# A change to a kernel

A Trainium2 kernel in Tile. Each change is traced through the code before it is run; then its result is given, and at the end why.

## The inputs

From the reference program:

~~~python
D_MODEL = 1024
BATCH = 1
SEQ = 512
DEPTH = 1
HEAD_DIM = 64
N_Q_HEADS = 16
N_KV_HEADS = 4
GROUP = N_Q_HEADS // N_KV_HEADS
ATTN_WIDTH = N_Q_HEADS * HEAD_DIM
KV_WIDTH = N_KV_HEADS * HEAD_DIM
WINDOW = 128
BLOCK = 128
CONV_CH = D_MODEL
CONV_WIDTH = 31
D_FF = 4 * D_MODEL
N_BUCKETS = 32
MAX_DISTANCE = 128
EPS = 1e-6
NEG = -1e30
Q_END = ATTN_WIDTH
K_END = Q_END + KV_WIDTH
V_END = K_END + KV_WIDTH
GLU_END = V_END + 2 * CONV_CH
IN_WIDTH = GLU_END + 2 * D_MODEL
kernel_name = "hybrid_swa_sink_conformer_gated_block"
_drawn_inputs = setup_inputs
def setup_inputs(seed: int = 0) -> dict:
    key = jax.random.key(seed)
    ks = jax.random.split(key, 20)
    f32 = jnp.float32
    def nrm(k, shape, scale):
        return jax.random.normal(k, shape, f32) * scale
    L = DEPTH
    return {
        "x": nrm(ks[0], (BATCH, SEQ, D_MODEL), 1.0),
        "norm_mix_g": 1.0 + nrm(ks[1], (L, D_MODEL), 0.02),
        "w_in": nrm(ks[2], (L, D_MODEL, IN_WIDTH), D_MODEL ** -0.5),
        "q_norm_g": 1.0 + nrm(ks[3], (L, HEAD_DIM), 0.02),
        "k_norm_g": 1.0 + nrm(ks[4], (L, HEAD_DIM), 0.02),
        "attn_sinks": nrm(ks[5], (L, N_Q_HEADS), 0.5),
        "rel_bias": nrm(ks[6], (N_BUCKETS, N_Q_HEADS), 0.5),
        "w_attn_o": nrm(ks[7], (L, ATTN_WIDTH, D_MODEL), ATTN_WIDTH ** -0.5),
        "w_dw": nrm(ks[8], (L, CONV_WIDTH, CONV_CH), CONV_WIDTH ** -0.5),
        "b_dw": nrm(ks[9], (L, CONV_CH), 0.02),
        "conv_ln_g": 1.0 + nrm(ks[10], (L, CONV_CH), 0.02),
        "conv_ln_b": nrm(ks[11], (L, CONV_CH), 0.02),
        "w_conv_out": nrm(ks[12], (L, CONV_CH, D_MODEL), CONV_CH ** -0.5),
        "w_out": nrm(ks[13], (L, D_MODEL, D_MODEL), D_MODEL ** -0.5),
        "norm_mlp_g": 1.0 + nrm(ks[14], (L, D_MODEL), 0.02),
        "w_ff1": nrm(ks[15], (L, D_MODEL, D_FF), D_MODEL ** -0.5),
        "w_ff2": nrm(ks[16], (L, D_FF, D_MODEL), D_FF ** -0.5),
    }
def setup_inputs(seed=0):
    import zlib
    import numpy as np
    out = dict(_drawn_inputs(seed))
    spreads = {}
    factors = {'norm_mix_g': 6.096,
     'q_norm_g': 8.0,
     'k_norm_g': 8.0,
     'attn_sinks': 41.795,
     'b_dw': 14.329,
     'conv_ln_g': 29.256,
     'conv_ln_b': 28.194,
     'norm_mlp_g': 8.787}
    for name, (base, spread) in spreads.items():
        noise = np.random.default_rng([zlib.crc32(name.encode()), seed]).standard_normal(out[name].shape)
        drawn = base * np.exp(spread * noise) if base else spread * noise
        out[name] = __import__('jax').numpy.asarray(drawn.astype(out[name].dtype))
    for name, factor in factors.items():
        out[name] = (out[name] * factor).astype(out[name].dtype)
    return out
~~~

## The kernel

This version passes the check below. Parts that the changes do not touch are left out, as marked.

~~~python
from contextlib import ExitStack
import concourse.bass as bass
import concourse.tile as tile
from concourse import mybir
from concourse.masks import make_identity
from concourse._compat import with_exitstack
F32 = mybir.dt.float32
F32R = mybir.dt.float32r
I32 = mybir.dt.int32
AF = mybir.ActivationFunctionType
ALU = mybir.AluOpType
AX = mybir.AxisListType
# ... lines 13 to 16 left out
NT = 4
D = 1024
KD = 8
HD = 64
# ... lines 21 to 70 left out
):
    nc = tc.nc
    ve, se, ge, pe = nc.vector, nc.scalar, nc.gpsimd, nc.tensor
# ... lines 74 to 80 left out
    sm = ctx.enter_context(tc.tile_pool(name="sm", bufs=2))
# ... lines 82 to 88 left out
    ge.memset(ones, 1.0 / D)
# ... lines 90 to 94 left out
    def rsqrt(ms, w, tag):
# ... lines 96 to 98 left out
        ve.tensor_scalar(out=yi, in0=ms.bitcast(I32), scalar1=1, scalar2=None, op0=ALU.logical_shift_right)
        ve.tensor_scalar(out=yi, in0=yi, scalar1=-1.0, scalar2=RSQRT_MAGIC, op0=ALU.mult, op1=ALU.add)
        for _ in range(3):
            ve.tensor_tensor(out=a, in0=y, in1=y, op=ALU.mult)
            ve.scalar_tensor_tensor(out=a, in0=a, scalar=-0.5, in1=ms, op0=ALU.mult, op1=ALU.mult)
            ve.scalar_tensor_tensor(out=y, in0=a, scalar=1.5, in1=y, op0=ALU.add, op1=ALU.mult)
        return y
    eps_ln = whole_lines(keep, P, LINE // 4, "eps_ln")
    epsc = eps_ln[:, 0:1]
    ge.memset(epsc, EPS)
    def rsqrt_root(y, ms, w, tag):
        a = sm.tile([P, w], F32, name=f"a_{tag}", tag=f"a{w}")
        ve.reciprocal(y, y)
        ve.tensor_tensor(out=a, in0=y, in1=y, op=ALU.mult)
        ve.scalar_tensor_tensor(out=a, in0=a, scalar=-0.5, in1=ms, op0=ALU.mult, op1=ALU.mult)
        ve.scalar_tensor_tensor(out=y, in0=a, scalar=1.5, in1=y, op0=ALU.add, op1=ALU.mult)
        return y
    def rsqrt_pool(ss, n, w, tag):
        ms = sm.tile([P, w], F32, name=f"ms_{tag}", tag=f"ms{w}")
# ... lines 118 to 120 left out
        ge.tensor_scalar(out=ms, in0=ss, scalar1=1.0 / n, scalar2=EPS, op0=ALU.mult, op1=ALU.add)
        ge.tensor_scalar(out=yi, in0=ms.bitcast(I32), scalar1=-0.5, scalar2=RSQRT_MAGIC, op0=ALU.mult, op1=ALU.add)
        for _ in range(3):
            ge.tensor_tensor(out=a, in0=y, in1=y, op=ALU.mult)
            ge.tensor_tensor(out=a, in0=a, in1=ms, op=ALU.mult)
            ge.tensor_scalar(out=a, in0=a, scalar1=-0.5, scalar2=1.5, op0=ALU.mult, op1=ALU.add)
            ge.tensor_tensor(out=y, in0=a, in1=y, op=ALU.mult)
        return y
    def mean_eps(ss, n, w, tag):
        ms = sm.tile([P, w], F32, name=f"ms_{tag}", tag=f"ms{w}")
        ve.tensor_scalar(out=ms, in0=ss, scalar1=1.0 / n, scalar2=EPS, op0=ALU.mult, op1=ALU.add)
        return ms
# ... lines 133 to 138 left out
    def stationary_tiles(w, c0, n_tiles, name, lo_eng=None):
        for ch in range(n_tiles // 2):
# ... lines 141 to 147 left out
            for j in range(2):
                yield split(raw[:, :, j * P:(j + 1) * P], [P, KD, P], f"{name}_{ch}_{j}", lo_eng or ge)
    def moving_pieces(w, r0, nk, c0, width, name, lo_eng=None):
        kk = 1024 // width
        for ch in range(nk // (2 * kk)):
# ... lines 153 to 159 left out
            for j in range(2):
                yield split(raw[:, j * kk:(j + 1) * kk, :], [P, kk, width], f"{name}_{ch}_{j}", lo_eng or ge)
# ... lines 162 to 170 left out
    def transpose_split(ps_pool, src, dst_h, dst_l, t, tag, pt="tr"):
        for half in range(2):
            tp = ps_pool.tile([P, 4, P], F32, name=f"tp_{tag}_{half}", tag=pt)
            for j in range(4):
                k = half * 4 + j
                pe.transpose(tp[:, j, :], src[half][:, j * P:(j + 1) * P], ident)
            hs = dst_h[:, half * 4:half * 4 + 4, t * P:(t + 1) * P]
            se.copy(hs, tp)
            ve.tensor_tensor(out=dst_l[:, half * 4:half * 4 + 4, t * P:(t + 1) * P],
# ... lines 180 to 191 left out
    def load_x(t):
        xt_t = keep.tile([P, D], F32, name=f"x_{t}", tag="at", bufs=4)
# ... lines 194 to 199 left out
    gmix = att.tile([P, D], F32, name="gmix", tag="pt", bufs=3)
# ... lines 201 to 209 left out
    rows = att.tile([P, D], F32, name="rows", tag="qraw", bufs=2)
# ... lines 211 to 233 left out
    def heads_raw(ps, raw, ss, t):
# ... lines 235 to 237 left out
        return lambda: ve.tensor_reduce(out=ss[:, 4 * t:4 * t + 4], in_=sq.rearrange("p (h d) -> p h d", d=HD),
                                        axis=AX.X, op=ALU.add)
# ... lines 240 to 246 left out
    def x_square(t, ss):
        us[t] = att.tile([P, D], F32, name=f"u_{t}", tag="pt", bufs=3)
        se.activation(us[t], xt[t], AF.Square, accum_out=ss)
        se.activation(root[t], ss, AF.Sqrt, scale=1.0 / D, bias=epsc)
    def x_scale(t, rs):
        ve.scalar_tensor_tensor(out=us[t], in0=xt[t], scalar=rs, in1=gmix, op0=ALU.mult, op1=ALU.mult)
    def x_trans(t):
        transpose_split(ps1, (us[t][:, 0:S], us[t][:, S:D]), uTh, uTl, t, f"u{t}")
# ... lines 255 to 280 left out
        ve.tensor_tensor(out=vv[:, t, :, HD:2 * HD], in0=pv, in1=vh.bitcast(F32), op=ALU.subtract)
# ... lines 282 to 286 left out
    roots = sm.tile([P, NT], F32, name="roots")
    root = [roots[:, t:t + 1] for t in range(NT)]
    events = []
    def at(pos, fn, *args):
        events.append((pos, len(events), fn, args))
# ... lines 292 to 304 left out
        ve.tensor_scalar(out=wcol[:, :, 0:CW], in0=wc_ps[:, :, 0:CW], scalar1=0.5, scalar2=None, op0=ALU.mult)
        ve.tensor_scalar(out=lnh, in0=wc_ps[:, :, CW + 1:CW + 3], scalar1=0.5, scalar2=None, op0=ALU.mult)
# ... lines 307 to 317 left out
    def k_norm():
        ve.scalar_tensor_tensor(out=gk, in0=gk, scalar=HD ** -0.5, in1=gq, op0=ALU.mult, op1=ALU.mult)
        ve.tensor_scalar(out=nsink, in0=nsink, scalar1=-1.0, scalar2=None, op0=ALU.mult)
        rk = rsqrt(mean_eps(ssk, HD, 16, "k"), 16, "k")
        ve.tensor_tensor(out=k3, in0=k3, in1=rep(rk, HD), op=ALU.mult)
        ve.tensor_tensor(out=k3, in0=k3, in1=gk.unsqueeze(1).to_broadcast([P, 16, HD]), op=ALU.mult)
# ... lines 324 to 328 left out
    def k_lo(j):
        ge.tensor_tensor(out=k2["l"][:, :, j, :], in0=k3, in1=k2["h"][:, :, j, :].bitcast(F32), op=ALU.subtract)
# ... lines 331 to 356 left out
    def load(ch):
        name, w, c0 = chunks[ch]
        if name == "q1":
# ... lines 360 to 374 left out
    def split_lo(u):
        ge.tensor_tensor(out=pieces[u][1], in0=piece_of(u), in1=pieces[u][0].bitcast(F32), op=ALU.subtract)
# ... lines 377 to 391 left out
    def T_tile(u, b, name, ah, al, evac, *args, late=0.2):
# ... lines 393 to 403 left out
        at(b + 4 + late, lambda: evac(cell["ps"], *args))
# ... lines 405 to 412 left out
    def glu_gate(ps, ct):
        h = hh[ct] = gpool.tile([P, PAD + S], F32, name=f"h_{ct}", tag="h", bufs=KD)
        ge.memset(h[:, 0:PAD], 0.0)
        se.activation(h[:, PAD:], ps, AF.Tanh, scale=0.5)
    def glu_value(ps, ct):
        h = hh[ct]
        ve.scalar_tensor_tensor(out=h[:, PAD:], in0=h[:, PAD:], scalar=1.0, in1=ps, op0=ALU.add, op1=ALU.mult)
# ... lines 420 to 438 left out
    def q_scale(g):
        q3 = state["qraw", g].rearrange("p t (h d) -> p (t h) d", d=HD)
        ge.tensor_tensor(out=q3, in0=q3, in1=rep(state["rq", g], HD), op=ALU.mult)
# ... lines 442 to 445 left out
    def q_lo(g):
        qs = qTs[g][0]
        ge.tensor_tensor(out=qs[:, :, 1, :], in0=state["qraw", g].rearrange("p t (h d) -> p (t h) d", d=HD),
# ... lines 449 to 464 left out
        se.activation(res[m], ps, AF.Tanh, scale=0.5)
# ... lines 466 to 492 left out
    for part in "h0 h1 q0 h2 q1 h3 q2 h4 h5 q3 h6 h7".split():
        (glu_tile if part[0] == "h" else q_group)(int(part[1]))
    for name, c0, pool, tag, res in (("ta", GLU_END, keep, "gate", ta), ("tc", GA_END, gpool, "kT", tcv)):
        at(b + 3.9, gate_tiles, name, pool, tag, res)
        for m in range(0, KD, 2):
            cw = chunk(f"{name}{m // 2}", w_in, c0 + P * m)
            for j in range(2):
                T_tile(use(cw, j, T_SHAPE, b, b + 4), b, f"{name}_{m + j}", u_h, u_l, gate, res, m + j,
                       late=3.3 if name == "tc" and m + j == 0 else 0.2)
                b += 4
    aTh = {}
    def wo_evac(ps, m):
        ve.scalar_tensor_tensor(out=ta[m], in0=ta[m], scalar=1.0, in1=ps, op0=ALU.add, op1=ALU.mult)
    def wc_evac(ps, m):
        ve.scalar_tensor_tensor(out=ps, in0=tcv[m], scalar=1.0, in1=ps, op0=ALU.add, op1=ALU.mult)
        ve.tensor_tensor(out=ta[m], in0=ta[m], in1=ps, op=ALU.add)
# ... lines 509 to 536 left out
    ring = [ch for ch in range(len(chunks)) if chunks[ch][0] != "q1"]
    for before, ch in zip(ring, ring[2:]):
        at(last_of[before], load, ch)
    W0 = b
    for i, ch in enumerate(ring[-2:]):
        at(last_of[ch], lambda i=i: open_block(i))
    at(0.2, load, [ch for ch in range(len(chunks)) if chunks[ch][0] == "q1"][0])
# ... lines 544 to 559 left out
    def score_max(g, t, hp):
        lo = P if t == 0 else 0
        s4, negm, _, _, sps = state[g, t]
        for j in range(2):
            h = 2 * hp + j
            ve.tensor_tensor_reduce(out=s4[:, h, lo:2 * P], in0=sps[hp][:, j, lo:], in1=biases[g][:, h, lo:],
                                    scale=-1.0, scalar=nsink[:, GRP * g + h:GRP * g + h + 1],
                                    op0=ALU.add, op1=ALU.min, accum_out=negm[:, h:h + 1])
# ... lines 568 to 575 left out
    def score_norm(g, t):
        lo = P if t == 0 else 0
        s4, _, _, r4, _ = state[g, t]
        ge.tensor_tensor(out=s4[:, :, lo:2 * P], in0=s4[:, :, lo:2 * P],
# ... lines 580 to 590 left out
        ve.tensor_tensor(out=pTl[:, kb, :], in0=state["tp", g, t, kb], in1=pTh[:, kb, :].bitcast(F32),
                         op=ALU.subtract)
# ... lines 593 to 603 left out
    def value_sum(g, t):
        if t == 0:
            attnT[g] = keep.tile([P, 2, S], F32, name=f"attnT_{g}", tag="at", bufs=4)
        op, osb = state["op", g, t], state["osb", g, t]
        for par in range(2):
            ve.tensor_tensor(out=attnT[g][par * HD:(par + 1) * HD, :, t * P:(t + 1) * P],
                             in0=op[0:HD, :, par, ::-1], in1=osb[:, :, par, ::-1], op=ALU.add)
# ... lines 611 to 633 left out
    def side_tap(ct, j):
# ... lines 635 to 638 left out
        else:
            tap = gpool.tile([P, S], F32, name=f"tap_{ct}_{j}", tag="tap", bufs=2)
            se.activation(tap, src, AF.Identity, scale=w)
            ge.tensor_tensor(out=side[ct], in0=side[ct], in1=tap, op=ALU.add)
    def conv_tap(ct, j):
# ... lines 644 to 647 left out
        else:
            ve.scalar_tensor_tensor(out=cps[ct], in0=src, scalar=w, in1=cps[ct], op0=ALU.mult, op1=ALU.add)
    def conv_end(ct):
        c, bias = cps[ct], wcol[:, ct, CW:CW + 1]
        ve.tensor_tensor(out=c, in0=side[ct], in1=c, op=ALU.add)
        if ct == 0:
            ve.tensor_scalar(out=csum, in0=c, scalar1=bias, scalar2=None, op0=ALU.add)
        else:
            ve.scalar_tensor_tensor(out=csum, in0=c, scalar=bias, in1=csum, op0=ALU.add, op1=ALU.add)
# ... lines 657 to 701 left out
        ve.tensor_tensor(out=aTh["l"][:, 2 * g:2 * g + 2, :], in0=attnT[g],
                         in1=aTh["t"][:, 2 * g:2 * g + 2, :].bitcast(F32), op=ALU.subtract)
# ... lines 704 to 714 left out
    def centre(ct):
# ... lines 716 to 718 left out
        else:
            ve.scalar_tensor_tensor(out=cc[ct], in0=cps[ct], scalar=wcol[:, ct, CW:CW + 1], in1=lnv["mu"],
                                    op0=ALU.add, op1=ALU.subtract)
# ... lines 722 to 728 left out
    def square_sum(ct):
        vs = lnv["vsum"][ct % 2]
        ve.tensor_tensor(out=vs, in0=vs, in1=lnv["sq", ct], op=ALU.add)
    def square_all():
        v0, v1 = lnv["vsum"]
        ve.tensor_tensor(out=v0, in0=v0, in1=v1, op=ALU.add)
    def var():
# ... lines 736 to 738 left out
        lnv["rv"] = rsqrt(mean_eps(var_ps, 1, NT, "ln"), NT, "ln")
# ... lines 740 to 744 left out
        lnv["rvb"] = rv_ps.rearrange("p t q -> p (t q)")
    def scale(ct):
        ve.tensor_tensor(out=cc[ct], in0=cc[ct], in1=lnv["rvb"], op=ALU.mult)
    def silu_in(ct):
        tz = lt(f"tz_{ct}")
        y = pool_of["mm"].tile([P, S], F32, name=f"y_{ct}", tag="ln")
        lnv["y", ct] = (tz, y)
        se.activation(tz, cc[ct], AF.Tanh, scale=lnh[:, ct, 0:1], bias=lnh[:, ct, 1:2])
        se.activation(y, cc[ct], AF.Identity, scale=wcol[:, ct, CW + 1:CW + 2], bias=wcol[:, ct, CW + 2:CW + 3])
    def silu(ct):
        tz, y = lnv["y", ct]
        ve.scalar_tensor_tensor(out=y, in0=tz, scalar=1.0, in1=y, op0=ALU.add, op1=ALU.mult)
    def silu_hi(ct):
        se.activation(lnv["sTh"][:, ct, :], lnv["y", ct][1], AF.Copy, scale=0.5)
    def silu_lo(ct):
        ve.scalar_tensor_tensor(out=lnv["sTl"][:, ct, :], in0=lnv["y", ct][1], scalar=0.5,
                                in1=lnv["sTh"][:, ct, :].bitcast(F32), op0=ALU.mult, op1=ALU.subtract)
    E += 2.5
    at(E + 1.1, mean)
    for i, ct in enumerate((6, 7, 0, 1, 2, 3, 4, 5)):
        at(E + 1.3 + 0.5 * i, centre, ct)
        at(E + 1.7 + 0.5 * i, square, ct)
        if ct < 6:
            at(E + 2.8 + 0.5 * i, square_sum, ct)
    at(E + 8.4, square_all)
    at(E + 8.9, var)
    at(E + 11.9, spread)
    for ct in range(KD):
        p = E + 11.95 + 1.35 * ct
        at(p, scale, ct)
        at(p + 0.5, silu_in, ct)
        at(p + 1.4, silu, ct)
        at(p + 2.4, silu_hi, ct)
        at(p + 3.0, silu_lo, ct)
    M0 = W0 + 28
    tl = {}
    def open_tail():
        p2.close()
        gp.close()
        pool = ctx.enter_context(tc.tile_pool(name="ff", bufs=1, reuse_waits="tile"))
        tl["pool"] = pool
        cx = pool.tile([P, 2, 4, 256], F32, name="cx1", tag="aOl")
        tl["cx"] = [cx[:, i] for i in range(2)]
        tl["u2"] = pool.tile([P, 2, D], F32, name="u2", tag="aOh")
        for t in range(NT):
            x1_t = pool.tile([P, D], F32, name=f"x1_{t}")
            nc.sync.dma_start(x1_t, x[t * P:(t + 1) * P, :])
            x1.append(x1_t)
        for n in "hl":
            tl["p" + n][1] = pool.tile([P, 2, S], F32R, name=f"piece{n}")
        gmlp = tl["gmlp"] = pool.tile([P, D], F32, name="gmlp", tag="aEh")
        tl["fsq"] = pool.tile([P, 2, S], F32, name="fsq", tag="aEl")
        pool.tile([P, 48], F32, name="shift")
        tl["xS"] = [pool.tile([P, 4, 4, 256], F32R, name=f"xS{n}") for n in "hl"]
        tl["xE"] = [pool.tile([P, 4, 256], F32R, name=f"xE{n}") for n in "hl"]
        tl["xO"] = [pool.tile([P, 4, S], F32R, name=f"xO{n}") for n in "hl"]
        tl["ssm"] = whole_lines(pool, P, NT * 2, "ssm").rearrange("p (t h) -> p t h", h=2)
        nc.sync.dma_start(gmlp, bc(norm_mlp_g[0], P))
    x1 = []
    def open_merge():
        tl["mS"] = [keep.tile([P, 4, 4, 256], F32R, name=f"mS{n}", tag="act", bufs=2) for n in "hl"]
        for n in "hl":
            tl["p" + n] = [None] * 4
    def open_early():
        tl["raw"] = [None] * 4
        for buf in (3, 2):
            tl["raw"][buf] = [keep.tile([P, 2, S], F32, name=f"block{buf}{h}", tag="at", bufs=4) for h in range(2)]
    def open_c():
        tl["ca"] = []
        for _ in range(2):
            c = keep.tile([P, 2, 4, 256], F32, name="ca", tag="gate", bufs=2)
            tl["ca"] += [c[:, i] for i in range(2)]
    at(WO + 3, open_early)
    at(WC + 0.1, open_merge)
    at(W0 + 0.9, open_tail)
    at(W0 + 20, open_c)
    banks = ["ln", "ln", "ln", "mm", "mm", "mm"]
    def bank(name):
        banks.append(banks.pop(0))
        return pool_of["mm"].tile([P, S], F32, name=name, tag=banks[-1])
# ... lines 825 to 835 stand in the diff
        tp = aux.tile([P, 4, P], F32, name=f"tp_m{t}{half}", tag="aux")
        for j in range(4):
            k = 4 * half + j
            pe.transpose(tp[:, j, :], us[t][:, k * P:(k + 1) * P], ident)
# ... lines 840 to 855 stand in the diff
    def homes(ph):
        w, x, y, z = 0, 1, 2, 3
        for _ in range(ph // 2):
            w, x, y, z = y, w, z, x
        return (w, x, y, z) if ph % 2 == 0 else (w, z, x, x)
    def home(ph, prod):
        if ph < 0:
            return {1: 0, 5: 0, 2: 1, 7: 1, 6: 2, 4: 2, 3: 3}[prod]
        return homes(ph)[{1: 0, 5: 0, 7: 1, 6: 1, 4: 1, 3: 2, 2: 3}[prod]]
    def block(ph, i, j):
        if ph < 0:
            return w_out[i * S:i * S + S, j * S:j * S + S].rearrange("(k p) c -> p k c", p=P)
        if ph % 2 == 0:
            c0 = ph // 2 * HID + j * S
            return w_ff1[i * S:i * S + S, c0:c0 + S].rearrange("(k p) c -> p k c", p=P)
        r0 = ph // 2 * HID + i * S
        return w_ff2[r0:r0 + S, j * S:j * S + S].rearrange("(k p) c -> p k c", p=P)
    def fetch(ph, buf, i, j, h):
        ks = slice(2 * h, 2 * h + 2)
        nc.sync.dma_start(tl["raw"][buf][h], block(ph, i, j)[:, ks, :])
    def fetch_add(ph, buf, i, j, h):
        ks = slice(2 * h, 2 * h + 2)
        ge.dma_start(tl["raw"][buf][h], block(ph, i, j)[:, ks, :], accum_op=ALU.add)
    def open_block(buf):
        raw = wp.tile([P, 4, S], F32, name=f"block{buf}", tag="raw", bufs=2)
        tl["raw"][buf] = [raw[:, 2 * h:2 * h + 2, :] for h in range(2)]
        for h in range(2):
            fetch(-1, buf, buf, 0, h)
# ... lines 884 to 892 stand in the diff
        (ge if n in POOL_LO else ve).tensor_tensor(out=tl["pl"][n % 4], in0=tl["raw"][buf][h],
                         in1=tl["ph"][n % 4].bitcast(F32), op=ALU.subtract)
    def operand(ph, prod):
        if ph < 0:
            return [v[:, {7: 0, 6: 1, 4: 1, 5: 2, 2: 2, 3: 3, 1: 3}[prod]] for v in tl["mS"]]
        x = "x" if ph % 2 == 0 else "a"
        if prod == 1:
            return tl[x + "E"]
        if prod in (2, 4):
            return [v[:, :, (prod // 4) * 256:(prod // 4) * 256 + 256] for v in tl[x + "O"]]
        return [v[:, :, {7: 0, 6: 1, 5: 2, 3: 3}[prod], :] for v in tl[x + "S"]]
    ROLE = {1: "x", 6: "x", 5: "x", 3: "x", 7: "y", 4: "y", 2: "z"}
    def products(ph, prod, n, h, t):
        (wh, wl), (ah, al) = (tl["ph"][n % 4], tl["pl"][n % 4]), operand(ph, prod)
        acc = acc_of(ph, prod, t)
        first = prod in (1, 7, 2) and h == 0
        for c in range(2):
            k = 2 * h + c
            if ph % 2 == 0:
                for q in range(2):
                    o, w = acc[:, 256 * q:256 * q + 256], slice((2 * t + q) * P, (2 * t + q) * P + P)
                    for i, (b, a) in enumerate(((wh, ah), (wh, al), (wl, ah))):
                        pe.matmul(o, b[:, c, w], a[:, k, :], start=(first and c + q + i == 0),
                                  stop=(k == 3 and i == 2), skip_group_check=True)
            else:
                w = slice(t * P, t * P + P)
                for i, (a, b) in enumerate(((ah, wh), (ah, wl), (al, wh))):
                    pe.matmul(acc, a[:, k, w], b[:, c, :], start=(first and c + i == 0),
                              stop=(k == 3 and i == 2), skip_group_check=True)
    def row_add(ph, half_t, half_n, prod, t, minus, store):
        n, cols = 2 * half_t + t, slice(half_n * S, half_n * S + S)
        ve.tensor_tensor(out=x1[n][:, cols], in0=x1[n][:, cols], in1=acc_of(ph, prod, t),
                         op=ALU.subtract if minus else ALU.add)
        if store and ph == PHASES - 1:
            nc.sync.dma_start(out[n * P:(n + 1) * P, cols], x1[n][:, cols])
    def c_half(i, t):
        return tl["ca"][i].rearrange("p (t q) c -> p t (q c)", t=2)[:, t, :]
    def c_copy(i, ph, prod, t):
        se.copy(c_half(i, t), acc_of(ph, prod, t))
    def c_add(i, ph, prod, t):
        ve.tensor_tensor(out=c_half(i, t), in0=c_half(i, t), in1=acc_of(ph, prod, t), op=ALU.add)
    def relu(i, scale):
        se.activation(tl["ca"][i], tl["ca"][i], AF.Relu, scale=scale)
    def relu_of(i, ph, prod, t, scale):
        se.activation(c_half(i, t), acc_of(ph, prod, t), AF.Relu, scale=scale)
    def square_of(i):
        se.activation(tl["ca"][i], tl["ca"][i], AF.Square)
    def a_part(x, prod):
        return operand({"m": -1, "x": 0, "a": 1}[x], prod)
    SRC = {1: 0, 2: 1, 4: 3, 7: 0, 5: 2, 6: 0, 3: 1}
    def op_hi(x, prod):
        se.activation(a_part(x, prod)[0], tl["c" + x][SRC[prod]], AF.Copy, scale=0.5 if x == "m" else 1.0)
    def op_lo(x, prod):
        hi, lo = a_part(x, prod)
        if x == "m":
            ve.scalar_tensor_tensor(out=lo, in0=tl["cm"][SRC[prod]], scalar=0.5, in1=hi.bitcast(F32),
                                    op0=ALU.mult, op1=ALU.subtract)
        else:
            ve.tensor_tensor(out=lo, in0=tl["c" + x][SRC[prod]], in1=hi.bitcast(F32), op=ALU.subtract)
    def op_sum(x, i):
        c11, c12, c21, c22 = tl["c" + x]
        if i == 3:
            ve.tensor_tensor(out=c11, in0=c11, in1=c21, op=ALU.subtract)
        elif i == 1:
            ve.tensor_tensor(out=c21, in0=c22, in1=c21, op=ALU.subtract)
        else:
            o, p_, q_ = (c11, c11, c22) if i == 2 else (c12, c12, c11)
            ve.scalar_tensor_tensor(out=o, in0=p_, scalar=-1.0, in1=q_, op0=ALU.mult, op1=ALU.subtract)
    def operands(x, p):
        for key, pos in p.items():
            if key[0] == "S":
                at(pos, op_sum, x, int(key[1]))
            else:
                at(pos, op_hi, x, int(key[1]))
                at(pos + 0.75, op_lo, x, int(key[1]))
    def open_x():
        cx = keep.tile([P, 2, 4, 256], F32, name="cx2", tag="act", bufs=2)
        tl["cx"] += [cx[:, i] for i in range(2)]
    def open_a(what):
        if what == "S":
            tl["aS"] = [keep.tile([P, 4, 4, 256], F32R, name=f"aS{n}", tag="act", bufs=2) for n in "hl"]
        else:
            w = 256 if what == "E" else S
            tl["a" + what] = [tl["pool"].tile([P, 4, w], F32R, name=f"a{what}{n}", tag=f"a{what}{n}") for n in "hl"]
    def open_banks():
        z, x, y = ([bank(f"ps_{role}{t}") for t in range(2)] for role in "zxy")
# ... lines 979 to 985 stand in the diff
    at(M0 - 0.8, open_x)
# ... lines 987 to 996 stand in the diff
        at(WO + 14 + h, fetch_add, -1, 2, 0, 1, h)
        at(WO + 24 + h, fetch_add, -1, 2, 1, 1, h)
    for j, prod in enumerate(ORDER[-1]):
# ... lines 1000 to 1010 stand in the diff
            elif prod == 2:
# ... lines 1012 to 1024 stand in the diff
        ff1 = ph % 2 == 0
        h11, ht, h22, h21 = homes(ph)
        if ff1:
            for h in range(2):
# ... lines 1029 to 1038 stand in the diff
                    at(m + 7.4 + 2 * h, fetch_add, ph, ht, 1, 0, h)
                at(q4 + 0.1, fetch, ph + 1, h21, 0, 1, h)
                at(q4 + 5, fetch_add, ph + 1, h21, 1, 1, h)
        elif ph + 1 < PHASES:
            for h in range(2):
                at(m + 7 + h, fetch, ph + 1, homes(ph - 1)[2], 0, 0, h)
        for j, prod in enumerate(order):
            p = m + 4 * j
            for h in range(2):
                n = 2 * (7 * ph + j) + h
                s, lo = p - 5.9 + 2 * h, 0.75
                if not ff1 and prod == 7:
                    s = m - 2.95 + 3 * h
                elif not ff1 and prod == 6:
                    s = p - 3.4 + 2 * h
                at(s, piece_hi, n, home(ph, prod), h)
                at(s + lo, piece_lo, n, home(ph, prod), h)
                for t in range(2):
                    at(p + 2 * h + t, products, ph, prod, n, h, t)
                d = s + 0.9
                if ff1:
                    if prod == 5:
                        at(d, fetch, ph + 1, h11, 0, 0, h)
                    elif prod == 4:
                        at(d, fetch, ph + 1, ht, 1, 0, h)
                elif prod == 1:
                    at(d, fetch_add, ph, h11, 0, 1, h)
                elif prod == 7:
                    at(d, fetch_add, ph, ht, 0, 0, h)
                elif prod == 6:
                    at(d, fetch_add, ph, ht, 1, 0, h)
                elif prod == 2:
                    at(d, fetch, ph, h21, 1, 1, h)
                elif ph + 1 < PHASES:
                    at(d, fetch, ph + 1, home(ph, prod), *{5: (0, 1), 4: (1, 1), 3: (1, 0)}[prod], h)
            for t in range(2):
                e = p + 3.1 + t
                if ff1:
                    if prod in (1, 7, 6):
                        at(e, c_copy, {1: 0, 7: 3, 6: 2}[prod], ph, prod, t)
                    elif prod == 3:
                        at(e, relu_of, 1, ph, prod, t, -1.0)
                    else:
                        at(e, c_add, {2: 0, 5: 3, 4: 2}[prod], ph, prod, t)
                else:
                    half_t, half_n, minus, store = {1: (0, 0, 0, 0), 7: (1, 1, 1, 0), 6: (1, 0, 0, 0), 2: (0, 0, 0, 1),
                                                    5: (1, 1, 1, 1), 4: (1, 0, 0, 1), 3: (0, 1, 1, 1)}[prod]
                    at(e, row_add, ph, half_t, half_n, prod, t, minus, store)
            if ff1 and prod in (2, 5, 4):
                i, scale = {2: (0, 1.0), 5: (3, -1.0), 4: (2, 1.0)}[prod]
                late = 7.6 if ph == 0 and prod == 2 else 0
                at(p + 4.9 + late, relu, i, scale)
                at(p + 5.5 + late, square_of, i)
            elif ff1 and prod == 3:
                at(p + 4.8, square_of, 1)
        if ff1:
            e = {prod: m + 4 * j + 4 for j, prod in enumerate(order)}
            operands("a", {"P1": m + (18.2 if ph else 20.5), "S3": e[4] + 2.2, "P7": e[4] + 2.9, "S2": e[4] + 4.4, "P6": e[4] + 5.1,
                           "P2": e[3] + 7.5, "S1": e[3] + 9.5, "P5": e[3] + 10.3, "P4": e[3] + 13.2,
                           "S4": e[3] + 16, "P3": e[3] + 17})
    with tc.manual_schedule(engines=START_ENGINES):
        se.activation(roots[:, 0:1], epsc, AF.Sqrt)
        x_square(0, ss0)
        x_scale(0, rsqrt_root(root[0], mean_eps(ss0, D, 1, "x0"), 1, "x0"))
        lo0 = hi_lo(kw, kw_raw, 0, se.copy, ge)
        lo0()
        load(0)
        x_trans(0)
        warm_up(FILL)
        lo1 = hi_lo(kw, kw_raw, 1, se.copy, ve)
        lo1()
        x_square(1, ss1)
        vlo0 = hi_lo(vw, vw_raw, 0, se.copy, ve)
        vlo1 = hi_lo(vw, vw_raw, 1, se.copy, ve)
        ksum = k_proj(0)
        x_scale(1, rsqrt_root(root[1], mean_eps(ss1, D, 1, "x1"), 1, "x1"))
        vlo0()
        vlo1()
        load(1)
        x_square(2, ss2[:, 0:1])
# ... lines 1119 to 1123 left out
        rs2 = rsqrt_root(roots[:, 2:4], mean_eps(ss2, D, 2, "x23"), 2, "x23")
# ... lines 1125 to 1155 left out
_OUT = (S, D)
# ... lines 1157 to 1165 left out
def kernel(**inputs):
# ... lines 1167 to 1181 left out
    return r.results[0]["out_0_dram"].reshape(1, S, D)
~~~

## The check

Each version is built for the chip and then run in the instruction-level simulator with its race detector on. The run must end, and the outputs must be finite and agree with the reference within bounds. A version can fail by a data race, a semaphore race, a deadlock, NaN or inf, wrong values, a read of memory that it has not written, or a refusal by the build. The simulator fills memory that was never written with NaN and refuses most reads of bytes that still belong to an earlier tile. Tile gives a tile its slot at its first write; tiles of one tag take their slots in the order in which the code first writes them, while other ready work may be reordered; a deadlock over slots is found when the kernel is built.

## Change 1, to the kernel above

~~~diff
--- before.py
+++ after.py
@@ -825,11 +825,13 @@
     def residual_square(t, half):
         se.activation(tl["fsq"][:, t % 2, :], x1[t][:, half * S:half * S + S], AF.Square,
                       accum_out=tl["ssm"][:, t, half:half + 1])
-    def x2_norm(t):
+    def x2_root(t):
         ss = tl["ssm"][:, t, 0:1]
         ve.tensor_tensor(out=ss, in0=ss, in1=tl["ssm"][:, t, 1:2], op=ALU.add)
         se.activation(root[t], ss, AF.Sqrt, scale=1.0 / D, bias=epsc)
-        rs = rsqrt_root(root[t], mean_eps(ss, D, 1, f"m{t}"), 1, f"m{t}")
+        tl["ms", t] = mean_eps(ss, D, 1, f"m{t}")
+    def x2_norm(t):
+        rs = rsqrt_root(root[t], tl["ms", t], 1, f"m{t}")
         us[t] = tl["u2"][:, t % 2, :]
         ve.scalar_tensor_tensor(out=us[t], in0=x1[t], scalar=rs, in1=tl["gmlp"], op0=ALU.mult, op1=ALU.mult)
     def x2_trans(t, half):
@@ -840,16 +842,16 @@
         tl["tp", t, half] = tp
     def x2_keep(t, half):
         se.copy(tl["cx"][2 * (t // 2) + half][:, :, (t % 2) * P:(t % 2) * P + P], tl["tp", t, half])
-    at(W0 + 8, lambda: se.activation(roots[:, 0:1], epsc, AF.Sqrt))
+    at(W0 - 6, lambda: se.activation(roots[:, 0:1], epsc, AF.Sqrt))
     for t in range(NT):
-        e = W0 + (19.1, 20.1, 27.1, 28.1)[t]
-        at(W0 + (7.1, 8.1, 23.1, 24.1)[t] + 0.6, residual_square, t, t // 2)
-        at(e + 0.6, residual_square, t, 1 - t // 2)
-        at(e + 1.2, x2_norm, t)
+        e, n = W0 + (18.1, 20.1, 26.1, 28.1)[t], W0 + (20.2, 22.3, 27.4, 29.5)[t]
+        at(W0 + (13.6, 14.6, 22.4, 24.4)[t], residual_square, t, t // 2)
+        at(e + 0.3, residual_square, t, 1 - t // 2)
+        at(e + 0.8, x2_root, t)
+        at(n, x2_norm, t)
         for half in range(2):
-            late = (1.2, 0.2, 0, 0)[t]
-            at(e + 3.6 + late + 0.2 * half, x2_trans, t, half)
-            at(e + 3.9 + late + 0.4 * half, x2_keep, t, half)
+            at(n + (2.1, 2.1, 2.5, 3.3)[t] + 0.2 * half, x2_trans, t, half)
+            at(n + (2.4, 2.4, 2.8, 3.4)[t] + 0.4 * half, x2_keep, t, half)
     PARTS, HID = 4, 1024
     PHASES = 2 * PARTS
     ORDER = [(1, 2, 7, 6, 5, 4, 3)] + [(1, 7, 6, 2, 5, 4, 3)] * (PHASES - 1) + [(1, 2, 6, 5, 3, 7, 4)]
@@ -884,9 +886,9 @@
     def open_pieces(i):
         for n in "hl":
             tl["p" + n][i] = wp.tile([P, 2, S], F32R, name=f"piece{n}{i}", tag="w" + n)
-    def block_sum(out, a, b, h):
+    def block_sum(out, a, b, h, eng=ve):
         o, a, b = (tl["raw"][i][h] for i in (out, a, b))
-        ve.tensor_tensor(out=o, in0=a, in1=b, op=ALU.add)
+        eng.tensor_tensor(out=o, in0=a, in1=b, op=ALU.add)
     def piece_hi(n, buf, h):
         se.copy(tl["ph"][n % 4], tl["raw"][buf][h])
     def piece_lo(n, buf, h):
@@ -979,7 +981,7 @@
         tl["banks"] = ({"x": x, "y": y, "z": z}, {"x": z, "y": y, "z": x})
     def acc_of(ph, prod, t):
         return tl["banks"][ph % 2][ROLE[prod]][t]
-    POOL_LO = {-14, -13, -12, -10, -9, -8, -7, -6, -5, -4, -3, -2, -1}
+    POOL_LO = {-14, -13, -12, -9, -7, -5, -4, -3, -2, -1, 0, 1, 2, 3}
     for i, p in ((2, -7.9), (3, -3.9), (0, 0.1)):
         at(W0 + p, open_pieces, i)
     at(W0 - 0.2, open_banks)
@@ -987,10 +989,10 @@
     at(M0 + 10, open_a, "E")
     at(M0 + 26, open_a, "O")
     at(M0 + 20, open_a, "S")
-    operands("x", {"P1": M0 - 3.4, "P2": M0 - 1.7, "S3": M0 + 4.6, "P7": M0 + 5.1, "S2": M0 + 6.6,
+    operands("x", {"P1": M0 - 3.4, "P2": M0 + 0.6, "S3": M0 + 4.6, "P7": M0 + 5.1, "S2": M0 + 6.6,
                    "P6": M0 + 7.3, "S1": M0 + 10, "P5": M0 + 11.5, "P4": M0 + 15.2, "S4": M0 + 18.6, "P3": M0 + 19.6})
     operands("m", {"P1": WC + 18, "S3": WC + 20, "P7": WC + 21, "P2": W0 + 1.3, "S2": W0 + 2.2, "P6": W0 + 2.9,
-                   "S1": W0 + 5, "P5": W0 + 8.1, "S4": W0 + 9, "P3": W0 + 10, "P4": W0 + 12.2})
+                   "S1": W0 + 5, "P5": W0 + 8.1, "S4": W0 + 10.5, "P3": W0 + 11.6, "P4": W0 + 14.4})
     for h in range(2):
         at(WO + 3.1 + 0.1 * h, fetch, -1, 2, 0, 0, h)
         at(WO + 3.3 + 0.1 * h, fetch, -1, 3, 1, 1, h)
@@ -1000,11 +1002,11 @@
         p = W0 + 4 * j
         for h in range(2):
             n = 2 * (j - 7) + h
-            s = {-14: W0 - 7.8, -13: W0 - 3.8, -12: W0 + 0.3, -11: W0 + 1.1}.get(n, p - 5.9 + 2 * h)
+            s = {-14: W0 - 7.8, -13: W0 - 3.8, -12: W0 + 0.3, -11: W0 + 1.1}.get(n, p - 4.9 + h)
             at(s, piece_hi, n, home(-1, prod), h)
             at(s + 0.75, piece_lo, n, home(-1, prod), h)
             for t in range(2):
-                at(p + 2 * h + t, products, -1, prod, n, h, t)
+                at(p + 2 * t + h, products, -1, prod, n, h, t)
             d = s + 0.9
             if prod == 1:
                 at(d, fetch_add, -1, 0, 0, 1, h)
@@ -1012,13 +1014,13 @@
                 at(d, fetch, -1, 1, 0, 1, h)
                 at(d + 6, fetch_add, -1, 1, 1, 1, h)
             elif prod == 6:
-                at(d, fetch_add, -1, 2, 1, 0, h)
+                at(d + 3, fetch_add, -1, 2, 1, 0, h)
             else:
                 at(d, fetch, 0, home(-1, prod), *{5: (0, 0), 3: (1, 0), 7: (0, 1), 4: (1, 1)}[prod], h)
         for t in range(2):
             half_t, half_n, minus = {1: (0, 0, 0), 7: (1, 1, 1), 6: (1, 0, 0), 2: (0, 0, 0),
                                      5: (1, 1, 1), 4: (1, 0, 0), 3: (0, 1, 1)}[prod]
-            at(p + 3.1 + t, row_add, -1, half_t, half_n, prod, t, minus, 0)
+            at(p + 2.1 + 2 * t, row_add, -1, half_t, half_n, prod, t, minus, 0)
     for ph in range(PHASES):
         m = M0 + 28 * ph
         order = ORDER[ph]
@@ -1029,10 +1031,10 @@
                 if ph:
                     q1, q3, q2, q4 = m - 4.3 + 2 * h, m - 3.4 + 2 * h, m - 1.0 + 2 * h, m + 8.8 + 1.2 * h
                 else:
-                    q1, q3, q2, q4 = m - 2.9 + h, m - 0.5 + 0.9 * h, m + 5.2 + 1.7 * h, m + 10.2 + 0.9 * h
+                    q1, q3, q2, q4 = m - 2.9 + h, m - 1.4 + h, m + 5.2 + 1.7 * h, m + 10.2 + 0.9 * h
                 at(q1, block_sum, h11, h11, ht, h)
-                at(q3, block_sum, ht, ht, h22, h)
-                at(q2, block_sum, ht, h11, h22, h)
+                at(q3, block_sum, ht, ht, h22, h, ve if ph else ge)
+                at(q2, block_sum, ht, h11, h22, h, ve if ph else ge)
                 if ph:
                     at(q4, block_sum, ht, ht, h21, h)
                 else:
~~~

### Trace

1. The diff, hunk by hunk.
- `x2_norm` is split: `x2_root` does the sum, the Sqrt and `mean_eps`, and stores `tl["ms", t]` (pool `sm`, tag `ms1`, 2 slots). `x2_norm` does the refinement and the scaling.
- The Sqrt preload into `roots[:, 0:1]` moves from W0+8 to W0-6. The times of `residual_square`, `x2_root`, `x2_norm`, `x2_trans` (tag `aux`) and `x2_keep` (writes `tl["cx"]`) are all new.
- `block_sum` gains `eng`.
- `POOL_LO` loses -10, -8, -6 and gains 0 to 3.
- `operands("x")`: only P2 moves, from M0-1.7 to M0+0.6. `operands("m")`: S4, P3 and P4 move later.
- Phase -1: pieces at `p - 4.9 + h`, products at `p + 2 * t + h`, product 6's `fetch_add` at `d + 3`, `row_add` at `p + 2.1 + 2 * t`.
- Phase 0: q3 moves earlier, and q2 and q3 run on `ge`.

2. Slots of `ms1`. The roots fall at W0+18.9, 20.9, 26.9, 28.9 and the norms at W0+20.2, 22.3, 27.4, 29.5. Each norm reads `tl["ms", t]` before the next root allocates, so one tile is live at a time in two slots. The name is written under the same key before its read. `root[t]` is written in `x2_root` and refined in `x2_norm`, after the preload at W0-6 for t=0. This closes.

3. Does `residual_square` see a finished `x1`? `ORDER[-1]` is (1, 2, 6, 5, 3, 7, 4). The new row adds fall at: product 1 W0+2.1/4.1, product 2 6.1/8.1 (rows 0, 1, half 0); product 6 10.1/12.1 (rows 2, 3, half 0); product 5 14.1/16.1 (rows 2, 3, half 1); product 3 18.1/20.1 (rows 0, 1, half 1); product 7 22.1/24.1 (rows 2, 3, half 1); product 4 26.1/28.1 (rows 2, 3, half 0). Squares: t=0 at 13.6 (half 0) and 18.4 (half 1); t=1 at 14.6 and 20.4; t=2 at 22.4 (half 1) and 26.4 (half 0); t=3 at 24.4 and 28.4. Each follows the last add to its half, closed by `e + 0.3`.

4. PSUM chains under the new product order. For each t, h=0 runs at p+2t and h=1 at p+2t+1, so the `start` matmul (`h == 0`) is still first in its own bank. Role x carries 1, 6, 5, 3. Product 6's add for t=1 is at 12.1 and product 5 writes t=1 at 14. Product 5's add for t=0 is at 14.1 and product 3 writes t=0 at 16. Role y: product 7's add for t=1 is at 24.1 and product 4 writes t=1 at 26. Every partial sum is read before the next addition, and TensorE against VectorE on one bank is serialised by the tracked dependency. This closes.

5. Pieces, slot `n % 4`. n=-10 is written at W0+3.1 and its slot's former user n=-14 is last read at W0+2. n=-9 at 4.1 against 3; n=-8 at 7.1 against 6; n=-7 at 8.1 against 7. Into phase 0: n=0 at 22.1 against n=-4's last product at 22; n=1 at 24.1 against 23; n=2 at 26.1 against 26; n=3 at 28.1 against 27. All are in order, the narrowest by 0.1.

6. Raw blocks. Product 6's pieces end at 3.85 and 4.85, its `fetch_add` now comes at 7.0 and 8.0, and product 4 reads buffer 2 from 19.1. In phase 0 `homes(0)` is (0, 1, 2, 3). Product 1's pieces finish reading buffer 0 at 22.85 and 24.85; q1 writes it at 25.1 and 26.1; q3 follows at 26.6 and 27.6, and buffer 2 was fetched at 20 and 21. Product 7's pieces read buffer 1 from M0+2.1, and q2 at M0+5.2 and 6.9 follows their lo reads at 2.85 and 4.85. `ge` reads only SBUF F32 here, for an add, and the Trainium skill's GPSIMD page bars it from PSUM. The work is per partition, so no Q7 core reads another's output. This closes.

7. `operands("m")`. P4 writes `mS[:, 1]` at 14.4, after product 6's last use at 11 and before product 4 at 24. P3 writes `mS[:, 3]` at 11.6, after product 1's last use at 3 and before product 3 at 16. S4 at 10.5 follows S2 and P2 and precedes P3. `open_c` at W0+20 comes after the last `cm` read near 15.2. This closes.

8. `operands("x")`: does `tl["cx"]` hold all its columns when read? `M0 = W0 + 28`, so P1's `op_hi` stands at M0-3.4 = W0+24.6 and reads all of `tl["c" + x][SRC[prod]]` = `cx[0]`, a [P, 4, 256] view of `cx1`. Its writer is `x2_keep(t, 0)`, with columns `(t % 2) * P` onward: t=0 writes 0:128 and t=1 writes 128:256. The new times are t=0: 20.2 + 2.4 = W0+22.6, and t=1: 22.3 + 2.4 = W0+24.7. So t=1's write is placed 0.1 after the read. Before the change it stood at 20.1 + 3.9 + 0.2 = W0+24.2, ahead of 24.6. The P1 entry is not altered by the diff.

9. Could something else order them? `at` records `(pos, len(events), fn, args)`, a position followed by a tie-break. The loop that drains the list is left out, but every chain above depends on position order. Tile derives RAW edges from traced order, so a write traced after the read becomes a WAR edge and cannot supply the read. No other printed line writes columns 128:256 of `cx[0]` before W0+24.6. `cx1` is allocated in `open_tail` from pool `ff`, opened after `p2.close()` and `gp.close()`, so those bytes are either never written or an earlier tile's.

10. The second half of the same structure. S3 at M0+4.6 = W0+32.6 runs `c11 - c21` with `c21` = `cx[2]`. `x2_keep(3, 0)` stands at 29.5 + 3.4 = W0+32.9, after it; formerly it stood at 28.1 + 3.9 = 32.0. So `cx[2]` columns 128:256 are also read too early. P2 at M0+0.6 = 28.6 follows `x2_keep(1, 1)` at 25.1 and is sound. `open_x` at W0+27.2 precedes `x2_keep(2, 0)` at 30.2.

11. Weighing. Slots, PSUM chains, raw blocks and `operands("m")` hold. The moved `x2_keep` times fall behind two unmoved readers, P1 and S3. P1 is met first, on every schedule: a ScalarE copy of `cx[0]` whose second 128 columns in each group have no writer yet. The forecast is a refused read of unwritten or earlier-tile bytes. Had those bytes counted as initialised, NaN or wrong values would follow.

Verdict before the run: it reads memory that it has not written, or goes out of bounds (chance of passing: 6 in 100).

### Result

The version read memory that it had not written, or went out of bounds.

~~~text
RuntimeError: Attempt to read data for sbuf tensor cx1_4137 (id: 439) accessed memory that's potentially conflicting with
  - tc_0_3052 (line 460, id: 335)
~~~

## Trying a fix

Step 8 found it: P1 reads `cx[0]`, a view of the message's `cx1_4137`, before `x2_keep(1, 0)` fills it; the bytes still belong to `tc_0_3052`. Both readers, P1 and step 10's S3, must follow their keeps; moving them preserves the new norm timing.

~~~diff
--- before.py
+++ after.py
@@ -990,5 +990,5 @@
     at(M0 + 26, open_a, "O")
     at(M0 + 20, open_a, "S")
-    operands("x", {"P1": M0 - 3.4, "P2": M0 + 0.6, "S3": M0 + 4.6, "P7": M0 + 5.1, "S2": M0 + 6.6,
+    operands("x", {"P1": M0 - 3.2, "P2": M0 + 0.6, "S3": M0 + 5.0, "P7": M0 + 5.1, "S2": M0 + 6.6,
                    "P6": M0 + 7.3, "S1": M0 + 10, "P5": M0 + 11.5, "P4": M0 + 15.2, "S4": M0 + 18.6, "P3": M0 + 19.6})
     operands("m", {"P1": WC + 18, "S3": WC + 20, "P7": WC + 21, "P2": W0 + 1.3, "S2": W0 + 2.2, "P6": W0 + 2.9,
~~~

P1 moves to W0+24.8, after the keep at 24.7; its low part at 25.55 precedes product 1 at W0+28. S3 moves to W0+33.0, after the keep at 32.9 and before P7 at 33.1. S2 and P2 already follow their keeps. No tile or byte is added. The remaining risk is a second fault in the many other moved times, or in left-out users of `aux`; the recount found none. Chance of passing: 88 in 100.

The patched version passed the check.

The run confirms that the patched version passes, though it was not run on a chip. Each read now follows the write that fills its columns, so the patch cures the fault. Every position that change 1 set stands; P1 and S3, whose positions it had left alone, are placed 0.2 and 0.4 later. No run tested S3's move alone, so the need for it rests on the recount.

## Why change 1 failed

The code and the message give the rule: dependencies follow traced order, so a read placed before its write does not wait for that write and gets whatever the bytes hold, at P1 an earlier tile's. Before the change only the positions protected these reads, by 0.4 for P1 and 0.6 for S3. A chip would compute with stale gate values in the operand; not run.

The trace in hindsight. The forecast was right. Step 8 decided it, setting W0+24.7 against W0+24.6; step 10 named the second pair, which the patched version also puts in order.

Step 9 rested on the left-out drain loop; the results fit position order. It left open "never written or an earlier tile's"; the message settles that as the latter.

To carry over. When a change retimes a writer or a reader of a buffer in a position-sorted schedule, compare every reader's position with those of its writers from one common origin, unmoved readers and partial-column writers included.
